# A change to a kernel

A Trainium2 kernel in raw Bass. Each change is traced through the code before it is run; then its result is given, and at the end why.

## The inputs

From the reference program:

~~~python
D_MODEL = 1024
BATCH = 1
SEQ = 512
DEPTH = 2
GRID_W = 64
N_FOURIER_GROUPS = 4
FOURIER_GROUP_DIM = 128
D_FOURIER = N_FOURIER_GROUPS * FOURIER_GROUP_DIM
N_Q_HEADS = 8
N_KV_HEADS = 2
HEAD_DIM = 64
D_ATTN = N_Q_HEADS * HEAD_DIM
D_KV = N_KV_HEADS * HEAD_DIM
ROPE_AXIS_DIM = HEAD_DIM // 2
ROPE_THETA = 10000.0
Q_BLOCK = 128
D_GATE = D_MODEL
SPLITS = [D_FOURIER,
          D_FOURIER + D_ATTN,
          D_FOURIER + D_ATTN + D_KV,
          D_FOURIER + D_ATTN + 2 * D_KV,
          D_FOURIER + D_ATTN + 2 * D_KV + D_GATE]
D_IN_PROJ = D_FOURIER + D_ATTN + 2 * D_KV + 2 * D_GATE
PEER_HEADS = 8
PEER_N_KEYS = 128
PEER_N_EXPERTS = PEER_N_KEYS * PEER_N_KEYS
PEER_TOPK = 16
PEER_QUERY_DIM = 256
PEER_HALF = PEER_QUERY_DIM // 2
PEER_TOKEN_BLOCK = 128
DEEPNORM_ALPHA = (2.0 * DEPTH) ** 0.25
DEEPNORM_BETA = (8.0 * DEPTH) ** -0.25
LN_EPS = 1e-5
RMS_EPS = 1e-6
kernel_name = "hybrid_fnet_gqa_peer_deepnorm_encoder"
_drawn_inputs = setup_inputs
def setup_inputs(seed: int = 0) -> dict:
    key = jax.random.key(seed)
    ks = jax.random.split(key, 20)
    nrm = jax.random.normal
    f32 = jnp.float32
    x = nrm(ks[0], (BATCH, SEQ, D_MODEL), f32)
    ln0_g = 1.0 + 0.02 * nrm(ks[1], (D_MODEL,), f32)
    ln0_b = 0.02 * nrm(ks[2], (D_MODEL,), f32)
    w_in = nrm(ks[3], (DEPTH, D_MODEL, D_IN_PROJ), f32) * D_MODEL ** -0.5
    b_gate = 0.01 * nrm(ks[4], (DEPTH, 2, D_MODEL), f32)
    q_norm_g = 1.0 + 0.02 * nrm(ks[5], (DEPTH, HEAD_DIM), f32)
    k_norm_g = 1.0 + 0.02 * nrm(ks[6], (DEPTH, HEAD_DIM), f32)
    w_branch_fourier = nrm(ks[7], (DEPTH, D_FOURIER, D_MODEL), f32) * D_FOURIER ** -0.5
    w_branch_attn = nrm(ks[8], (DEPTH, D_ATTN, D_MODEL), f32) * D_ATTN ** -0.5
    w_out = nrm(ks[9], (DEPTH, D_MODEL, D_MODEL), f32) * (DEEPNORM_BETA * D_MODEL ** -0.5)
    ln1_g = 1.0 + 0.02 * nrm(ks[10], (DEPTH, D_MODEL), f32)
    ln1_b = 0.02 * nrm(ks[11], (DEPTH, D_MODEL), f32)
    peer_w_query = nrm(ks[12], (DEPTH, D_MODEL, PEER_HEADS * PEER_QUERY_DIM), f32) * D_MODEL ** -0.5
    peer_sub_keys = nrm(ks[13], (DEPTH, PEER_HEADS, 2, PEER_N_KEYS, PEER_HALF), f32) * PEER_HALF ** -0.5
    peer_u = nrm(ks[14], (DEPTH, PEER_N_EXPERTS, D_MODEL), f32) * D_MODEL ** -0.5
    peer_v = nrm(ks[15], (DEPTH, PEER_N_EXPERTS, D_MODEL), f32) * (DEEPNORM_BETA * PEER_HEADS ** -0.5)
    ln2_g = 1.0 + 0.02 * nrm(ks[16], (DEPTH, D_MODEL), f32)
    ln2_b = 0.02 * nrm(ks[17], (DEPTH, D_MODEL), f32)
    return {"x": x, "ln0_g": ln0_g, "ln0_b": ln0_b, "w_in": w_in, "b_gate": b_gate,
            "q_norm_g": q_norm_g, "k_norm_g": k_norm_g,
            "w_branch_fourier": w_branch_fourier, "w_branch_attn": w_branch_attn,
            "w_out": w_out, "ln1_g": ln1_g, "ln1_b": ln1_b,
            "peer_w_query": peer_w_query, "peer_sub_keys": peer_sub_keys,
            "peer_u": peer_u, "peer_v": peer_v, "ln2_g": ln2_g, "ln2_b": ln2_b}
def setup_inputs(seed=0):
    import zlib
    import numpy as np
    out = dict(_drawn_inputs(seed))
    spreads = {}
    factors = {'b_gate': 8.0, 'q_norm_g': 8.0, 'k_norm_g': 8.0}
    for name, (base, spread) in spreads.items():
        noise = np.random.default_rng([zlib.crc32(name.encode()), seed]).standard_normal(out[name].shape)
        drawn = base * np.exp(spread * noise) if base else spread * noise
        out[name] = __import__('jax').numpy.asarray(drawn.astype(out[name].dtype))
    for name, factor in factors.items():
        out[name] = (out[name] * factor).astype(out[name].dtype)
    return out
~~~

## The kernel

This version passes the check below. Parts that the changes do not touch are left out, as marked.

~~~python
from contextlib import ExitStack
import concourse.bass as bass
from concourse import mybir
F32 = mybir.dt.float32
F32R = mybir.dt.float32r
F16 = mybir.dt.float16
U32 = mybir.dt.uint32
ALU = mybir.AluOpType
ACT = mybir.ActivationFunctionType
AX_X = mybir.AxisListType.X
P = 128
S, D, DEPTH = 512, 1024, 2
TB, KD = S // P, D // P
# ... lines 14 to 16 left out
NORMED = HEADS + KV_HEADS
QKV = (HEADS + 2 * KV_HEADS) * HD
RH, KEYS, TOPK = 8, 128, 16
ALPHA = (2.0 * DEPTH) ** 0.25
LN_EPS, RMS_EPS = 1e-5, 1e-6
SCALE = float(HD) ** -0.5
LOWEST = -3.0e38
GATE_SCALE = 2.0 ** 15
# ... lines 25 to 30 left out
P_Q, P_XF, P_KV, P_DFT = 0, 2, 4, 5
P_GF, P_WF, P_GA, P_WA, P_OUT = 6, 10, 12, 16, 18
P_QUERY, P_TAB = 22, 30
NP = P_TAB + 4 * NG
EG = 14
E_BEFORE = 12
# ... lines 37 to 66 left out
C_IDENT, C_IOTA, C_DFT, C_COS, C_SIN = 0, 128, 256, 512, 768
N_CONST = 1024
class Tally:
    def __init__(self, sem, pre, per):
        self.sem, self.pre, self.per = sem, pre, per
    def at(self, layer, n):
        return self.pre + layer * self.per + n
class Chain:
    def __init__(self, eng, sem, base):
        self.eng, self.sem, self.base, self.n = eng, sem, base, 0
    def mark(self, ins):
        self.n += 1
        ins.then_inc(self.sem, 1)
        return self.n
    def wait(self, n=None):
        self.eng.wait_ge(self.sem, self.base + (self.n if n is None else n))
# ... lines 83 to 85 left out
def build(nc, x, stream, keys, ln0, ln1, ln2, qk_gain, gate_bias, consts, out):
    ctx = ExitStack()
    with ctx:
        def sb(name, shape, dt=F32):
            return ctx.enter_context(nc.sbuf_tensor(name, shape, dt))
        def sem(name):
            return ctx.enter_context(nc.semaphore(name))
        def tally(name, pre, per):
            return Tally(sem(name), pre, per)
        X = sb("X", [P, TB, D])
        XTh = sb("XTh", [P, KD, S], F32R)
        XTl = sb("XTl", [P, KD, S], F32R)
# ... lines 98 to 100 left out
        C = sb("C", [P, N_CONST])
        LNP = sb("LNP", [P, 2, D])
        QKG = sb("QKG", [P, 2, HD])
        GB = sb("GB", [P, 2, KD])
        stats = sb("stats", [P, TB, 2, 6])
        mv = sb("mv", [P, TB, 2])
        rs = sb("rs", [P, 4, TB * NORMED])
# ... lines 108 to 193 left out
        Wh = [overlay(f"Wh{i}", kib, [P, CG, S], F32R) for i, kib in enumerate((16, 0))]
        Wl = [overlay(f"Wl{i}", kib, [P, CG, S], F32R) for i, kib in enumerate((32, 8))]
        gate = [overlay(f"gate{i}", kib, [P, S, CG]) for i, kib in enumerate((80, 56))]
        acts_in = [overlay(f"acts_in{i}", 72 - 8 * i, [P, CG, S]) for i in range(2)]
        bank = [ctx.enter_context(nc.psum_tensor(f"bank{i}", [P, S], F32)) for i in range(8)]
        early_acts = nc.dram_tensor("early_acts", [EG * CG, P, S], F32, kind="Internal").ap()
        dense = nc.dram_tensor("dense_gates", [NG, P, S, CG], F32, kind="Internal").ap()
        landed = [sem(f"landed{i}") for i in range(LANDINGS)]
        high_part = tally("high_part", 0, 2 * (NS - A_PIECES - 2 * SG))
        high_within = tally("high_within", 0, 2 * A_PIECES)
# ... lines 204 to 209 stand in the diff
        key_in = tally("key_in", 0, 16)
        x_normed = tally("x_normed", TB, 2 * TB)
        xt_bank = tally("xt_bank", TB, 4 * TB)
        xt_high = tally("xt_high", TB, 4 * TB)
        xt_low = tally("xt_low", TB, 4 * TB)
        root_in = tally("root_in", 2, 6)
        root_out = tally("root_out", 2, 6)
# ... lines 217 to 296 left out
        gate_tail = tally("gate_tail", 0, 2)
        acc_zero = tally("acc_zero", 0, 1)
# ... lines 299 to 306 stand in the diff
        went_on = sem("went_on")
        FILL = [("gf", m) for m in range(KD)] + [("wf", m) for m in range(KD)] + [("ga", m) for m in range(KD)]
# ... lines 309 to 348 left out
        TURN_LOW, TURN_HIGH = [0, 1, 2, 3], [4, 5, 6, 7]
        TURN_WITHIN = {(1, 1): 2, (0, 2): 3}
# ... lines 351 to 354 left out
        def _(sp):
            flat = stream.rearrange("l n p w -> (l n) p w")
            for s in range(LANDINGS):
# ... lines 358 to 367 stand in the diff
                        sp.wait_ge(split.sem, r * (2 * LANDINGS) + 2 * (s - LANDINGS + 1 + ahead))
                        sp.dma_start(landing[s][:], flat[r * LANDINGS + s]).then_inc(landed[s], 16)
            def wide_rows(l, n):
                quarters = flat[l * NP + P_OUT + 2 * n:l * NP + P_OUT + 2 * n + 2]
                for s in range(LANDINGS):
                    sp.wait_ge(split.sem, split.at(l, 2 * (P_OUT + 2 * n + s - LANDINGS + 1)))
                    sp.dma_start(landing[s][:].rearrange("p (c w) -> p c w", c=2),
                                 quarters[:, :, s * PIECE // 2:(s + 1) * PIECE // 2].rearrange("c p w -> p c w")
                                 ).then_inc(landed[s], 16)
            def seven_pieces(l):
                def up_piece(k, s):
                    n = S_FIRST + 2 * k + s
                    sp.wait_ge(split.sem, split.at(l, 2 * (n - LANDINGS + 1)))
                    sp.dma_start(landing[s][:], flat[4 * k + (l * NP + P_UV + 4 + 2 * s)]).then_inc(landed[s], 16)
                def down_piece(k, s):
                    sp.dma_start(vraw[s][:].rearrange("p c w -> p (c w)"),
                                 flat[4 * k + (l * NP + P_UV + 5 + 2 * s)]).then_inc(v_landed[s].sem, 16)
                def plain_piece(n, s, piece):
                    sp.wait_ge(split.sem, split.at(l, 2 * (n + s - LANDINGS + 1)))
                    sp.dma_start(landing[s][:], flat[l * NP + piece]).then_inc(landed[s], 16)
# ... lines 388 to 391 left out
                for s in range(2):
                    sp.wait_ge(spilled[s].sem, spilled[s].at(l, 16 * (S // 64)))
                sp.wait_ge(gate_tail.sem, gate_tail.at(l, 2))
                for s in range(2):
                    down_piece(0, s)
                with sp.Fori(0, SG - 1) as k:
                    up_piece(k + 1, 0)
                    up_piece(k + 1, 1)
                    sp.wait_ge(v_low.sem, v_low.at(l, 7 * k + (P4 + 1)))
                    down_piece(k + 1, 0)
                    sp.wait_ge(v_low.sem, v_low.at(l, 7 * k + 7))
# ... lines 403 to 408 left out
            for l in range(DEPTH):
# ... lines 410 to 412 left out
                    wide_rows(l, n)
                rounds((l * NP + P_OUT + 4) // LANDINGS, (l * NP + P_VA) // LANDINGS, fewer)
# ... lines 415 to 427 stand in the diff
                return x[:, h * PIECE // 2:(h + 1) * PIECE // 2]
            def by_chunks(x, h):
                return x[:].rearrange("p (c h w) -> p h c w", c=2, h=2)[:, h]
# ... lines 431 to 437 stand in the diff
                    pool.sem_inc(went_on, 1)
                    for h in range(2):
                        if sevens is not None:
                            pool.wait_ge(seven_done.sem, seven_done.at(l, sevens[s][h]))
# ... lines 442 to 447 stand in the diff
                for s in range(LANDINGS):
                    pool.wait_ge(landed[s], 16)
# ... lines 450 to 455 stand in the diff
                    pool.sem_inc(went_on, 1)
                    for h in range(2):
                        pool.wait_ge(high_within.sem, high_within.at(l, r * (2 * LANDINGS) + (2 * s + h + 1 - 2 * A_FIRST)))
                        low_half(s, h)
            def seven_lows(l, k):
# ... lines 461 to 464 left out
                def down_low(i):
                    pool.wait_ge(v_high.sem, v_high.at(l, 7 * k + (i + 1)))
                    nc.gpsimd.tensor_tensor(unit(part_l, i), block_of(*UNIT_BLOCK[i]), unit(part_h, i).bitcast(F32),
                                            ALU.subtract).then_inc(v_low.sem, 1)
                def table_sum(n, lows, out, left, right):
# ... lines 470 to 472 left out
                    nc.gpsimd.tensor_tensor(block_of(*out), block_of(*left), block_of(*right),
                                            ALU.subtract).then_inc(t_added.sem, 1)
                b11, b12, b21, b22 = (0, 0), (0, 1), (1, 0), (1, 1)
                pool.sem_inc(went_on, 1)
# ... lines 477 to 489 left out
            def pieces_of(l):
                with pool.Fori(1, P_OUT // LANDINGS) as r:
                    split_round(l, r, 0)
                for n in range(2):
                    split_round(l, P_OUT // LANDINGS + n, 0, by_chunks)
                for s in range(LANDINGS):
                    for h in range(2):
                        pool.sem_inc(went_on, 1)
                        pool.wait_ge(high_part.sem, high_part.at(l, 2 * (P_QUERY + s) + h + 1))
                        low_half(s, h)
                with pool.Fori(P_QUERY // LANDINGS + 1, A_FIRST // LANDINGS) as r:
                    split_round(l, r, 0)
# ... lines 502 to 505 left out
                split_round(l, S_DOWN // LANDINGS, A_PIECES + 2 * SG, in_two,
                            [[7 * SG - 7 + (P4 + 1), 7 * SG - 7 + (P7 + 1)], [7 * SG, 7 * SG]])
                with pool.Fori(S_DOWN // LANDINGS + 1, NS // LANDINGS) as r:
                    split_round(l, r, A_PIECES + 2 * SG)
# ... lines 510 to 520 stand in the diff
                act.wait_ge(root_in.sem, count)
                nc.scalar.activation(rs[:, 1, cols], rs[:, 0, cols], ACT.Sqrt).then_inc(root_out.sem, 1)
            def xt_parts(tbs, banks, at, order=by_block):
                for i, (tb, h) in enumerate(order(tbs)):
                    act.wait_ge(xt_bank.sem, at(i + 1))
                    nc.scalar.copy(XTh[:, 4 * h:4 * h + 4, tb * P:(tb + 1) * P],
# ... lines 527 to 542 stand in the diff
                act.dma_start(LNP[:], ln1[l].partition_broadcast(P)).then_inc(ln_in.sem, 16)
                act.dma_start(QKG[:], qk_gain[l].partition_broadcast(P)).then_inc(par_in.sem, 16)
                act.dma_start(GB[:], gate_bias[l]).then_inc(par_in.sem, 16)
                for tb in range(TB):
                    act.wait_ge(used.sem, used.at(l, P_Q + 2))
                    nc.scalar.copy(qkv[:, tb, 0:S], bank[tb][:]).then_inc(q_copied.sem, 1)
                root(root_in.at(l, 1), slice(0, TB * HEADS))
                for c in range(GROUPS):
                    act.wait_ge(used.sem, used.at(l, P_XF + c // 2 + 1))
                    nc.scalar.copy(xfT[:, c, :], bank[XF_BANK[c]][:]).then_inc(xf_copied.sem, 1)
                for h in range(2):
                    act.wait_ge(used.sem, used.at(l, P_KV + 1))
                    nc.scalar.copy(qkv[:, 2 * h:2 * h + 2, S:QKV],
# ... lines 556 to 563 left out
                for g in range(GROUPS):
# ... lines 565 to 571 left out
                    nc.scalar.copy(sines[:, g, :], bank[SIN_BANK[g]][:, 0:HALF]).then_inc(sines_copied.sem, 1)
                def fill_gates(u):
                    for i, (kind, m) in enumerate(FILL):
# ... lines 575 to 577 left out
                        dst, w, done = (Gf, 0, gatef) if kind == "gf" else (Ga, 1, gatea)
                        nc.scalar.activation(dst[:, m, :], bank[6 + i % 2][:], ACT.Sigmoid,
                                             bias=GB[:, w, m:m + 1]).then_inc(done.sem, 1)
                def stack_copy(i):
                    act.wait_ge(qk_turned.sem, qk_turned.at(l, i + 1))
                    dst = stacked(i)
                    nc.scalar.copy(dst, bank[i % 6][0:dst.shape[0], :]).then_inc(qk_copied.sem, 1)
# ... lines 585 to 611 left out
                for u in range(32):
# ... lines 613 to 615 left out
                    nc.scalar.activation(prob[:, u % 2, :], bank[u % 2][:], ACT.Exp, bias=att[:, 1, u:u + 1],
                                         scale=SCALE, accum_out=att[:, 2, u:u + 1]).then_inc(exped.sem, 1)
# ... lines 618 to 698 left out
                for tb in range(TB):
                    act.wait_ge(route_turned.sem, route_turned.at(l, tb + 1))
                    ts = slice(tb * P, (tb + 1) * P)
# ... lines 702 to 704 left out
                    nc.scalar.activation(wth[:, ts], bank[4 + tb][:, 2 * P:3 * P], ACT.Copy,
                                         scale=GATE_SCALE).then_inc(w_split.sem, 1)
                early_piece(E_BEFORE - 1, 0, True)
                high_ahead(0, E_BEFORE + 1)
                def gate_block(b):
                    for k in range(2):
                        act.wait_ge(spilled[k].sem, spilled[k].at(l, 16 * b))
                        for q in range(8):
                            act.wait_ge(gated.sem, gated.at(l, 16 * b + (8 * k + q + 1)))
                            dst = spill[:, k, :, 4 * q:4 * q + 4, :].rearrange("p g t j -> p t g j")
# ... lines 715 to 724 left out
                def early_half(b, c):
                    slot = (2 * E_BEFORE + c) % 4
                    piece = E_BEFORE + c // 2
# ... lines 728 to 783 left out
                def seven_group(k, par, last):
                    def multiplied(n):
                        return seven_done.sem, seven_done.at(l, 7 * k + n)
                    def added(n):
# ... lines 788 to 850 left out
                for par in range(2):
                    down_highs(EG - 2 + par, par, (used.sem, used.at(l, S_DOWN + 2 * (EG - 2 + par))), None)
# ... lines 853 to 862 stand in the diff
            def inv_root(ch, n_out, cols):
                v, r0 = rs[:, 2, cols], rs[:, 1, cols]
                a, r = rs[:, 0, cols], rs[:, 3, cols]
                nc.vector.reciprocal(a, v).then_inc(root_in.sem, 1)
                dve.wait_ge(root_out.sem, n_out)
                ch.link(nc.vector.scalar_tensor_tensor(out=a, in0=v, scalar=-0.5, in1=r0, op0=ALU.mult, op1=ALU.mult))
                ch.link(nc.vector.tensor_tensor(a, a, r0, ALU.mult))
# ... lines 870 to 876 stand in the diff
                    ch.mark(nc.vector.bn_aggr(mv[:, tb, :], stats[:, tb, :, :].rearrange("p a b -> p (a b)")))
# ... lines 878 to 909 stand in the diff
                for i, (tb, h) in enumerate(order(tbs)):
                    dve.wait_ge(xt_high.sem, at(i + 1))
                    part = XTh[:, 4 * h:4 * h + 4, tb * P:(tb + 1) * P].bitcast(F32)
                    nc.vector.tensor_tensor(XTl[:, 4 * h:4 * h + 4, tb * P:(tb + 1) * P],
                                            bank[banks[i]][:].rearrange("p (k t) -> p k t", k=4),
                                            part, ALU.subtract).then_inc(xt_low.sem, 1)
            pre = Chain(dve, dve_step, 0)
            for pair in range(2):
                for tb in (2 * pair, 2 * pair + 1):
# ... lines 919 to 927 stand in the diff
            with dve.Fori(0, DEPTH) as l:
                dve.sem_clear(dve_step)
                ch = Chain(dve, dve_step, 0)
                def gained(w):
                    g4 = QKG[:, w, :].rearrange("p (r c d) -> p r c d", r=2, c=2)
                    cos_g, sin_g = tables[:, w, 0, :, :], tables[:, w, 1, :, :]
                    ch.mark(nc.vector.tensor_tensor(cos_g, cos, QKG[:, w, :].unsqueeze(1).broadcast_to([P, TB, HD]),
                                                    ALU.mult))
                    for c in range(2):
                        half = [x.rearrange("p t (r c d) -> p t r c d", r=2, c=2)[:, :, :, c, :] for x in (sin_g, sin)]
                        ch.mark(nc.vector.tensor_tensor(
                            half[0], half[1], g4[:, :, 1 - c, :].unsqueeze(1).broadcast_to([P, TB, 2, HD // 4]), ALU.mult))
                def norm_heads(a, b, first, turn, n_root):
# ... lines 941 to 1038 left out
                for u in range(32):
# ... lines 1040 to 1045 left out
                    nc.vector.tensor_scalar(prob[:, u % 2, :], prob[:, u % 2, :], attr[:, u:u + 1], None,
                                            ALU.mult).then_inc(prob_ready.sem, 1)
                    if u in Y_UNITS:
                        g = Y_UNITS.index(u)
                        dve.wait_ge(y_high.sem, y_high.at(l, g + 1))
                        nc.vector.tensor_tensor(yTl[:, g, :], yf[:, g, :], yTh[:, g, :].bitcast(F32),
                                                ALU.subtract).then_inc(y_low.sem, 1)
# ... lines 1053 to 1056 left out
                def mixed_rest(m):
                    dve.wait_ge(mixed_high.sem, mixed_high.at(l, m + 1))
                    nc.vector.tensor_tensor(XTl[:, m, :], bank[m % 4][:], XTh[:, m, :].bitcast(F32),
                                            ALU.subtract).then_inc(mixed_low.sem, 1)
                dve.wait_ge(yf_gated.sem, yf_gated.at(l, KD))
                for m in range(KD):
# ... lines 1063 to 1065 left out
                    nc.vector.tensor_tensor(mix, mix, Ga[:, m, :], ALU.mult).then_inc(ya_gated.sem, 1)
                    dve.wait_ge(ya_gated.sem, ya_gated.at(l, m + 1))
                    nc.vector.tensor_tensor(mix, mix, Gf[:, m, :], ALU.add).then_inc(mixed.sem, 1)
# ... lines 1069 to 1071 left out
                for tb in range(TB):
                    dve.wait_ge(*first_ready(l, tb))
                    xs = X[:, tb, 0:S]
                    nc.vector.scalar_tensor_tensor(out=xs, in0=xs, scalar=ALPHA, in1=bank[4 + tb][:],
                                                   op0=ALU.mult, op1=ALU.add).then_inc(resid.sem, 1)
                    dve.wait_ge(resid.sem, resid.at(l, tb + 1))
                    half_stats(ch, tb, 0)
                for pair in range(2):
                    for tb in (2 * pair, 2 * pair + 1):
                        dve.wait_ge(*rows_ready(l, 0, tb, P_OUT + 4))
                        xs = X[:, tb, S:D]
                        nc.vector.scalar_tensor_tensor(out=xs, in0=xs, scalar=ALPHA, in1=bank[tb][:],
# ... lines 1084 to 1090 stand in the diff
                    n0 = ch.n
                    for half in (0, 8):
                        for tb in range(TB):
                            ch.wait(ch.n - (TB - 1) if ch.n - n0 >= TB else n0)
                            ch.mark(nc.vector.max(vals(tb)[:, half:half + 8], scores(tb)))
                        for tb in range(TB):
                            ch.wait(ch.n - (TB - 1))
                            ch.mark(nc.vector.max_index(idx(tb)[:, half:half + 8], vals(tb)[:, half:half + 8],
                                                        scores(tb)))
                        if half == 0:
                            for tb in range(TB):
                                ch.wait(ch.n - (TB - 1))
                                ch.mark(nc.vector.match_replace(scores(tb), vals(tb)[:, 0:8], scores(tb), LOWEST))
                for h in range(RH):
                    dve.wait_ge(ks_copied.sem, ks_copied.at(l, h + 1))
                    dve.sem_inc(went_on, 1)
# ... lines 1107 to 1109 left out
                    ch.wait()
                    for n in (1, 2, 3, 4, 0):
                        rows, wide = (1 << n if n < 4 else 1), TOPK >> n
# ... lines 1113 to 1120 left out
                    ch.wait()
                    dve.sem_inc(went_on, 1)
                    dve.wait_ge(head_cut.sem, head_cut.at(l, h + 1))
                    dve.sem_inc(went_on, 1)
                    best(LEVELS[-1] + 1, lambda tb: cand[:, tb, :], lambda tb: sv[:, tb, h, :],
                         lambda tb: pos[:, tb, h, :])
                ch.wait()
                s3 = sv[:].rearrange("p t h k -> p (t h) k")
                ch.link(nc.vector.tensor_copy(gsum[:, 0, :].unsqueeze(2), s3[:, :, 0:1]))
                nc.vector.tensor_tensor(s3, s3, gsum[:, 0, :].unsqueeze(2).broadcast_to([P, TB * RH, TOPK]),
                                        ALU.subtract).then_inc(sv_shifted.sem, 1)
# ... lines 1132 to 1167 left out
                for tb in range(TB):
                    dve.wait_ge(route_copied.sem, route_copied.at(l, tb + 1))
                    dve.wait_ge(w_split.sem, w_split.at(l, tb + 1))
                    ts = slice(tb * P, (tb + 1) * P)
# ... lines 1172 to 1317 left out
                def gather_seven(group, half, step):
                    dst, j = [(x12, 0), (x21, 0), (x12, 1), (x21, 1), (x22, 0), (x22, 1)][2 * step + half]
                    dve.wait_ge(seven_added.sem, seven_added.at(l, 7 * SG))
                    dve.wait_ge(y_added.sem, y_added.at(l, 4 * group + (2 * half + 1)))
                    nc.vector.tensor_tensor(dst[:, j, :], dst[:, j, :], acc[:, j, :], ALU.add).then_inc(acc_step.sem, 1)
# ... lines 1323 to 1344 left out
                def last_half(tb, h):
# ... lines 1346 to 1351 left out
                    rows = bank[2 * tb + h][:]
                    nc.vector.tensor_tensor(rows, X[:, tb, h * S:(h + 1) * S], rows, ALU.add).then_inc(y_resid.sem, 1)
# ... lines 1354 to 1359 left out
                        last_stats(tb, h, 2 * h + tb + 1)
                norm_root(ch, 0, root_out.at(l, 5), ln_in.at(l, 32))
# ... lines 1362 to 1370 stand in the diff
                for tb in (2, 3):
                    with dve.If_lt(dve.to_reg(l), DEPTH - 1):
                        low_parts([tb - 2], TURN_LOW[2 * tb - 4:2 * tb - 2], lambda n: xt_high.at(l, 3 * TB + 2 * tb - 4 + n))
# ... lines 1374 to 1387 stand in the diff
                nc.tensor.matmul(dst, sth, mvh, start=first, stop=False)
                nc.tensor.matmul(dst, sth, mvl, start=False, stop=False)
                return nc.tensor.matmul(dst, stl, mvh, start=False, stop=last)
            def turn_x(tbs, banks, normed, low=None, order=by_block):
                for i, (tb, h) in enumerate(order(tbs)):
                    if h == 0:
                        pe.wait_ge(x_normed.sem, normed(tb + 1))
                    if low is not None:
                        pe.wait_ge(xt_low.sem, low(i))
                    for k in range(4):
                        c = 4 * h + k
                        ins = nc.tensor.transpose(bank[banks[i]][:, k * P:(k + 1) * P],
# ... lines 1400 to 1406 stand in the diff
                    pe.wait_ge(split.sem, split.at(l, 2 * n + (half + 1)))
                    return part_h[slot], part_l[slot]
                def columns(n, banks, kc, movh, movl):
                    for c, b in enumerate(banks):
                        if c % (len(banks) // 2) == 0:
                            ph, pl = piece(n, n % 2, c // (len(banks) // 2))
                        for k in range(kc):
                            w = slice((c * kc + k) * P, (c * kc + k + 1) * P)
# ... lines 1415 to 1434 stand in the diff
                    columns(P_XF + n, [bank[XF_BANK[2 * n]], bank[XF_BANK[2 * n + 1]]], KD, XTh, XTl)
                for tb in range(TB):
                    pe.wait_ge(q_copied.sem, q_copied.at(l, tb // 2 + 1))
                    for k in range(KD):
                        if k % (KD // 2) == 0:
                            ph, pl = piece(P_KV, P_KV % 2, k // (KD // 2))
                        ts, w = slice(tb * P, (tb + 1) * P), slice(k * 256, (k + 1) * 256)
# ... lines 1442 to 1447 stand in the diff
                                           dft[:, 0:P], start=True, stop=True)
                ins.then_inc(chan_done.sem, 1)
                pe.wait_ge(q_copied.sem, q_copied.at(l, TB))
# ... lines 1451 to 1458 left out
                ph, pl = piece(P_DFT, P_DFT % 2, 1)
# ... lines 1460 to 1497 left out
                def filler():
                    n = P_GF
                    for i, (kind, m) in enumerate(FILL):
# ... lines 1501 to 1507 left out
                        if m % (per // 2) == 0:
                            ph, pl = piece(n, n % 2, m % per // (per // 2))
# ... lines 1510 to 1564 left out
                for m in range(KD):
                    n = P_WA + m // 4
                    if m % 2 == 0:
                        ph, pl = piece(n, n % 2, m % 4 // 2)
# ... lines 1569 to 1575 left out
                def out_rows(dst, n, tb, midway=None):
                    ph, pl = piece(P_OUT + n, (P_OUT + n) % 2)
                    ph, pl = [x[:].rearrange("p (c k w) -> p c k w", c=2, k=4) for x in (ph, pl)]
                    for k in range(4):
# ... lines 1580 to 1583 left out
                        kk = n % 2 * 4 + k
                        if n < 2 and tb == 0:
                            pe.wait_ge(mixed_low.sem, mixed_low.at(l, kk + 1))
                        ts = slice(tb * P, (tb + 1) * P)
# ... lines 1588 to 1607 left out
                for pair in range(2):
                    if pair == 1:
                        turn_x([3], [6, 7], lambda n: x_normed.at(l, n), lambda i: xt_low.at(l, TB + i + 3))
                    for h in range(2):
                        if pair == 0 and h == 1:
                            pe.wait_ge(resid.sem, resid.at(l, 4 + TB))
                        ts = slice(pair * 2 * P, (pair + 1) * 2 * P)
                        for f in range(2):
                            ph, pl = piece(P_QUERY + h, (P_QUERY + h) % 2, f)
# ... lines 1617 to 1673 left out
                def dense_gates(b, first):
                    for q in range(16):
# ... lines 1676 to 1679 left out
                        for t in range(4):
                            dst = bank[4 + q % 4][:, t * P:(t + 1) * P]
# ... lines 1682 to 1694 left out
                def up(half, n, slot, bank_free):
                    for c in (2 * half, 2 * half + 1):
                        ph, pl = piece(n, slot, c % 2)
# ... lines 1698 to 1703 left out
                def weighed_rows(dst, wh, wl, n, slot, tb, before_last=None):
                    ph, pl = piece(n, slot)
                    for c in range(CG):
# ... lines 1707 to 1710 left out
                        ts, w = slice(tb * P, (tb + 1) * P), slice(c * S, (c + 1) * S)
# ... lines 1712 to 1726 left out
                def seven_products(k, par, i):
# ... lines 1728 to 1730 left out
                    for j in range(2):
                        ts = slice(j * P, (j + 1) * P)
# ... lines 1733 to 1784 left out
def shape_tables():
# ... lines 1786 to 1801 left out
    scale = 1.0 / np.sqrt(float(S * P))
    pos_dft = np.zeros((P, PIECE))
    for a in range(2):
        rows = b[a * P:(a + 1) * P]
# ... lines 1806 to 1817 left out
    consts, pos_dft = shape_tables()
# ... lines 1819 to 1865 left out
~~~

## The check

Each version is built for the chip and then run in the instruction-level simulator with its race detector on. The run must end, and the outputs must be finite and agree with the reference within bounds. A version can fail by a data race, a semaphore race, a deadlock, NaN or inf, wrong values, a read of memory that it has not written, or a refusal by the build. The simulator fills memory that was never written with NaN and refuses most reads of bytes that still belong to an earlier tile.

## Change 1, to the kernel above

~~~diff
--- before.py
+++ after.py
@@ -204,6 +204,8 @@
         split = tally("split", 0, 2 * NS)
         used = tally("used", 0, NS)
         x_in = [sem(f"x_in{tb}") for tb in range(TB)]
+        gains_in = sem("gains_in")
+        ident_in = sem("ident_in")
         const_in = sem("const_in")
         ln_in = tally("ln_in", 16, 32)
         par_in = tally("par_in", 0, 32)
@@ -299,8 +301,11 @@
         acc_step = tally("acc_step", 0, 6)
         first_halves = tally("first_halves", 0, 3)
         y_resid = tally("y_resid", 0, 2 * TB)
+        x_banked = sem("x_banked")
+        rooted = tally("rooted", 1, 1)
         x_centred = sem("x_centred")
         x_scaled = sem("x_scaled")
+        x_last = sem("x_last")
         x_out = sem("x_out")
         out_done = sem("out_done")
         dve_step = sem("dve_step")
@@ -358,10 +363,11 @@
                 for tb in (2 * s, 2 * s + 1):
                     sp.dma_start(X[:, tb, :], x[tb * P:(tb + 1) * P]).then_inc(x_in[tb], 16)
                 if s == 0:
-                    sp.dma_start(LNP[:], ln0.partition_broadcast(P)).then_inc(ln_in.sem, 16)
+                    sp.dma_start(LNP[:, 0:1], ln0[0:1].partition_broadcast(P)).then_inc(gains_in, 16)
+                    sp.dma_start(C[:, 0:C_IOTA], consts[:, 0:C_IOTA]).then_inc(ident_in, 16)
+                    sp.dma_start(LNP[:, 1:2], ln0[1:2].partition_broadcast(P)).then_inc(ln_in.sem, 16)
                 sp.dma_start(landing[s][:], flat[s]).then_inc(landed[s], 16)
-                if s == 0:
-                    sp.dma_start(C[:], consts).then_inc(const_in, 16)
+            sp.dma_start(C[:, C_IOTA:], consts[:, C_IOTA:]).then_inc(const_in, 16)
             def rounds(first, end, ahead):
                 with sp.Fori(first, end) as r:
                     for s in range(LANDINGS):
@@ -415,13 +421,13 @@
                 seven_pieces(l)
                 rounds((l * NP + P_VA) // LANDINGS, (l * NP + P_UV) // LANDINGS, fewer + (S_DOWN + 4 - P_VA))
                 begin = (l + 1) * NP // LANDINGS
-            for tb in range(TB):
-                if tb < TB - 1:
-                    sp.wait_ge(x_out, tb + 1)
-                else:
-                    sp.wait_ge(x_normed.sem, x_normed.at(DEPTH - 1, TB + 1))
+            for tb, added in enumerate((1, 2, 4)):
+                sp.wait_ge(x_out, added)
                 sp.dma_start(out[tb * P:(tb + 1) * P], X[:, tb, :]).then_inc(out_done, 16)
-            sp.wait_ge(out_done, 16 * TB)
+            sp.wait_ge(x_last, 1)
+            sp.dma_start(out[3 * P:4 * P, 0:S], X[:, 3, 0:S]).then_inc(out_done, 16)
+            sp.wait_ge(out_done, 16 * (TB + 1))
+        TAIL_ROWS = [(0, slice(0, D)), (1, slice(0, D)), (2, slice(0, S)), (2, slice(S, D))]
         @block.gpsimd
         def _(pool):
             def in_two(x, h):
@@ -431,7 +437,7 @@
             def low_half(s, h, halves=in_two):
                 nc.gpsimd.tensor_tensor(halves(part_l[s], h), halves(landing[s], h), halves(part_h[s], h).bitcast(F32),
                                         ALU.subtract).then_inc(split.sem, 1)
-            def split_round(l, r, skipped, halves=in_two, sevens=None):
+            def split_round(l, r, skipped, halves=in_two, sevens=None, last_after=None):
                 for s in range(LANDINGS):
                     pool.wait_ge(landed[s], l * (8 * NS) + (r * 16 + 16))
                     pool.wait_ge(used.sem, used.at(l, r * LANDINGS + (s - SPLITS + 1)))
@@ -442,6 +448,8 @@
                         nc.gpsimd.tensor_scalar(halves(part_h[s], h), halves(landing[s], h), 1.0, 0.0, ALU.mult,
                                                 ALU.add).then_inc(high_part.sem, 1)
                         pool.wait_ge(high_part.sem, high_part.at(l, r * (2 * LANDINGS) + (2 * (s - skipped) + h + 1)))
+                        if (s, h) == (1, 1) and last_after is not None:
+                            pool.wait_ge(rooted.sem, last_after)
                         low_half(s, h, halves)
             def first_round():
                 pool.wait_ge(x_normed.sem, 2)
@@ -450,6 +458,8 @@
                     pool.sem_inc(went_on, 1)
                     for h in range(2):
                         pool.wait_ge(high_part.sem, 2 * s + h + 1)
+                        if (s, h) == (1, 1):
+                            pool.wait_ge(rooted.sem, 1)
                         low_half(s, h)
             def low_round(l, r):
                 for s in range(LANDINGS):
@@ -510,11 +520,11 @@
             first_round()
             pieces_of(0)
             with pool.Fori(1, DEPTH) as l:
-                split_round(l, 0, 0)
+                split_round(l, 0, 0, last_after=rooted.at(l, 0))
                 pieces_of(l)
-            for tb in range(TB - 1):
-                pool.wait_ge(x_scaled, tb + 1)
-                nc.gpsimd.tensor_tensor(X[:, tb, :], X[:, tb, :], LNP[:, 1, :], ALU.add).then_inc(x_out, 1)
+            for n, (tb, w) in enumerate(TAIL_ROWS):
+                pool.wait_ge(x_scaled, n + 1)
+                nc.gpsimd.tensor_tensor(X[:, tb, w], X[:, tb, w], LNP[:, 1, w], ALU.add).then_inc(x_out, 1)
         @block.scalar
         def _(act):
             def root(count, cols):
@@ -527,16 +537,25 @@
                                    bank[banks[i]][:].rearrange("p (k t) -> p k t", k=4)).then_inc(xt_high.sem, 1)
             for k in range(2):
                 act.sem_inc(spilled[k].sem, 16)
+            def scaled_rows(tb, w, n_centred):
+                act.wait_ge(x_centred, n_centred)
+                nc.scalar.activation(X[:, tb, w], X[:, tb, w], ACT.Copy, scale=rs[:, 3, tb:tb + 1]).then_inc(x_scaled, 1)
             def first_highs(s):
                 act.wait_ge(landed[s], 16)
                 for h in range(2):
                     w = slice(h * PIECE // 2, (h + 1) * PIECE // 2)
                     nc.scalar.copy(part_h[s][:, w], landing[s][:, w]).then_inc(high_part.sem, 1)
+            def row_to_banks(tb):
+                act.wait_ge(x_in[tb], 16)
+                for h in range(2):
+                    nc.scalar.copy(bank[2 * tb + h][:], X[:, tb, h * S:(h + 1) * S]).then_inc(x_banked, 1)
             root(1, slice(0, 2))
             first_highs(0)
             xt_parts([0, 1], TURN_LOW, lambda n: n)
             first_highs(1)
+            row_to_banks(2)
             root(2, slice(2, 4))
+            row_to_banks(3)
             with act.Fori(0, DEPTH) as l:
                 xt_parts([2, 3], TURN_HIGH, lambda n: xt_bank.at(l, n))
                 act.wait_ge(x_normed.sem, x_normed.at(l, 0))
@@ -853,10 +872,14 @@
                 root(root_in.at(l, 5), slice(0, 2))
                 with act.If_lt(act.to_reg(l), DEPTH - 1):
                     xt_parts([0, 1], TURN_LOW, lambda n: xt_bank.at(l, 3 * TB + n))
+                with act.If_eq(act.to_reg(l), DEPTH - 1):
+                    for tb in range(2):
+                        scaled_rows(tb, slice(0, D), 2 * tb + 2)
                 root(root_in.at(l, 6), slice(2, 4))
-            for tb in range(TB - 1):
-                act.wait_ge(x_centred, tb + 1)
-                nc.scalar.activation(X[:, tb, :], X[:, tb, :], ACT.Copy, scale=rs[:, 3, tb:tb + 1]).then_inc(x_scaled, 1)
+            for h in range(2):
+                scaled_rows(2, slice(h * S, (h + 1) * S), 4 + h + 1)
+            act.wait_ge(x_last, 2)
+            act.dma_start(out[3 * P:4 * P, S:D], X[:, 3, S:D]).then_inc(out_done, 16)
         @block.vector
         def _(dve):
             dve.sem_inc(seven_added.sem, 7)
@@ -870,7 +893,7 @@
                 ch.link(nc.vector.scalar_tensor_tensor(out=r, in0=a, scalar=1.5, in1=r0, op0=ALU.add, op1=ALU.mult))
             def half_stats(ch, tb, h, rows=None):
                 ch.mark(nc.vector.bn_stats(stats[:, tb, h, :], X[:, tb, h * S:(h + 1) * S] if rows is None else rows))
-            def norm_root(ch, pair, n_root, n_par):
+            def norm_root(ch, pair, n_root, n_par=None):
                 ch.wait()
                 cols = slice(2 * pair, 2 * pair + 2)
                 for tb in (2 * pair, 2 * pair + 1):
@@ -878,32 +901,42 @@
                 ch.wait()
                 ch.link(nc.vector.tensor_scalar(rs[:, 2, cols], mv[:, cols, 1], LN_EPS, None, ALU.add))
                 inv_root(ch, n_root, cols)
-                dve.wait_ge(ln_in.sem, n_par)
-                dve.sem_inc(went_on, 1)
-            def centred(ch, tb, to_x):
-                halves = [(bank[2 * tb + h][:], slice(h * S, (h + 1) * S)) for h in range(2)]
-                for rows, w in halves:
-                    ch.mark(nc.vector.scalar_tensor_tensor(out=X[:, tb, w] if to_x else rows, in0=rows,
-                                                           scalar=mv[:, tb, 0:1], in1=LNP[:, 0, w],
-                                                           op0=ALU.subtract, op1=ALU.mult))
-                ch.wait()
-                return halves
+                if n_par is not None:
+                    dve.wait_ge(ln_in.sem, n_par)
+                    dve.sem_inc(went_on, 1)
+            def banks_of(tb):
+                return [(bank[2 * tb + h][:], slice(h * S, (h + 1) * S)) for h in range(2)]
+            def centre(dst, rows, tb, w):
+                return nc.vector.scalar_tensor_tensor(out=dst, in0=rows, scalar=mv[:, tb, 0:1], in1=LNP[:, 0, w],
+                                                      op0=ALU.subtract, op1=ALU.mult)
+            def scale_and_shift(rows, tb, w):
+                return nc.vector.scalar_tensor_tensor(out=X[:, tb, w], in0=rows, scalar=rs[:, 3, tb:tb + 1],
+                                                      in1=LNP[:, 1, w], op0=ALU.mult, op1=ALU.add)
             def normed_banks(ch, tbs):
                 for tb in tbs:
-                    for rows, w in centred(ch, tb, False):
-                        ins = nc.vector.scalar_tensor_tensor(out=X[:, tb, w], in0=rows, scalar=rs[:, 3, tb:tb + 1],
-                                                             in1=LNP[:, 1, w], op0=ALU.mult, op1=ALU.add)
+                    for rows, w in banks_of(tb):
+                        ch.mark(centre(rows, rows, tb, w))
+                    ch.wait()
+                    for rows, w in banks_of(tb):
+                        ins = scale_and_shift(rows, tb, w)
                     ins.then_inc(x_normed.sem, 1)
-            def centred_rows(ch, tbs):
+            def centred_rows(tbs):
                 for tb in tbs:
-                    centred(ch, tb, True)
-                    dve.sem_inc(x_centred, 1)
-            def layer_norm(ch, pair, n_root, n_par):
-                norm_root(ch, pair, n_root, n_par)
-                for tb in (2 * pair, 2 * pair + 1):
+                    for rows, w in banks_of(tb):
+                        centre(X[:, tb, w], rows, tb, w).then_inc(x_centred, 1)
+            def last_rows(ch, tb):
+                for rows, w in banks_of(tb):
+                    ch.mark(centre(rows, rows, tb, w))
+                ch.wait()
+                for rows, w in banks_of(tb):
+                    scale_and_shift(rows, tb, w).then_inc(x_last, 1)
+            def normed_rows(ch, tbs, bias_in=None):
+                for tb in tbs:
                     xb = X[:, tb, :]
                     ch.link(nc.vector.scalar_tensor_tensor(out=xb, in0=xb, scalar=mv[:, tb, 0:1], in1=LNP[:, 0, :],
                                                            op0=ALU.subtract, op1=ALU.mult))
+                    if bias_in is not None:
+                        dve.wait_ge(ln_in.sem, bias_in)
                     nc.vector.scalar_tensor_tensor(out=xb, in0=xb, scalar=rs[:, 3, tb:tb + 1], in1=LNP[:, 1, :],
                                                    op0=ALU.mult, op1=ALU.add).then_inc(x_normed.sem, 1)
             def low_parts(tbs, banks, at, order=by_block):
@@ -919,9 +952,15 @@
                     dve.wait_ge(x_in[tb], 16)
                     half_stats(pre, tb, 0)
                     half_stats(pre, tb, 1)
-                layer_norm(pre, pair, pair + 1, 16)
+                norm_root(pre, pair, pair + 1)
                 if pair == 0:
+                    dve.wait_ge(gains_in, 16)
+                    normed_rows(pre, (0, 1), 16)
                     low_parts([0, 1], TURN_LOW, lambda n: n)
+            dve.sem_inc(rooted.sem, 1)
+            for tb in (2, 3):
+                dve.wait_ge(x_banked, 2 * (tb - 1))
+                normed_banks(pre, (tb,))
             low_parts([2, 3], TURN_HIGH, lambda n: xt_high.at(0, n))
             dve.wait_ge(const_in, 16)
             pre.link(nc.vector.tensor_copy(iota2[:], iota.unsqueeze(2).broadcast_to([P, KEYS, 2])))
@@ -1084,7 +1123,8 @@
                                                        op0=ALU.mult, op1=ALU.add).then_inc(resid.sem, 1)
                         dve.wait_ge(resid.sem, resid.at(l, 4 + tb + 1))
                         half_stats(ch, tb, 1)
-                    layer_norm(ch, pair, root_out.at(l, 3 + pair), ln_in.at(l, 16))
+                    norm_root(ch, pair, root_out.at(l, 3 + pair), ln_in.at(l, 16))
+                    normed_rows(ch, (2 * pair, 2 * pair + 1))
                     low_parts([2 * pair, 2 * pair + 1], [4, 5, 6, 7], lambda n: xt_high.at(l, TB + TB * pair + n),
                               by_half if pair == 0 else by_block)
                 def best(width, scores, vals, idx):
@@ -1362,9 +1402,9 @@
                 steps = ch.n
                 with dve.If_lt(dve.to_reg(l), DEPTH - 1):
                     normed_banks(ch, (0, 1))
-                ch.n = steps
                 with dve.If_eq(dve.to_reg(l), DEPTH - 1):
-                    centred_rows(ch, (0, 1))
+                    centred_rows((0, 1))
+                    dve.sem_inc(dve_step, ch.n - steps)
                 for tb in (2, 3):
                     last_half(tb, 0)
                     last_stats(tb, 0, tb + 3)
@@ -1374,14 +1414,15 @@
                     last_half(tb, 1)
                     last_stats(tb, 1, tb + 5)
                 norm_root(ch, 1, root_out.at(l, 6), ln_in.at(l, 32))
+                dve.sem_inc(rooted.sem, 1)
                 steps = ch.n
                 with dve.If_lt(dve.to_reg(l), DEPTH - 1):
                     normed_banks(ch, (2, 3))
                     low_parts([2, 3], TURN_HIGH, lambda n: xt_high.at(l, 4 * TB + n))
                 ch.n = steps
                 with dve.If_eq(dve.to_reg(l), DEPTH - 1):
-                    centred_rows(ch, (2,))
-                    normed_banks(ch, (3,))
+                    centred_rows((2,))
+                    last_rows(ch, 3)
         @block.tensor
         def _(pe):
             def product(dst, sth, stl, mvh, mvl, first, last):
@@ -1400,7 +1441,7 @@
                                                   X[:, tb, c * P:(c + 1) * P], ident)
                     ins.then_inc(xt_bank.sem, 1)
             pe.sem_inc(seven_done.sem, 1)
-            pe.wait_ge(const_in, 16)
+            pe.wait_ge(ident_in, 16)
             turn_x([0, 1], TURN_LOW, lambda n: n)
             with pe.Fori(0, DEPTH) as l:
                 def piece(n, slot, half=0):
@@ -1415,20 +1456,24 @@
                             ins = product(b[:], ph[:, w], pl[:, w], movh[:, k, :], movl[:, k, :],
                                           k == 0, k == kc - 1)
                     ins.then_inc(used.sem, 1)
-                for pair in range(2):
+                def by_rows(a):
+                    return [(tb, k) for tb in (a, a + 1) for k in range(4)]
+                def by_piece_halves(a):
+                    return [(tb, 2 * h + k) for h in range(2) for tb in (a, a + 1) for k in range(2)]
+                for pair, steps in enumerate((by_piece_halves(0), by_rows(2))):
                     for n in range(2):
                         ph, pl = piece(P_Q + n, (P_Q + n) % 2)
-                        for tb in (2 * pair, 2 * pair + 1):
-                            pe.wait_ge(xt_low.sem, xt_low.at(l, 2 * tb + 1 + n - TB))
-                            for k in range(4):
-                                if k == 2:
-                                    piece(P_Q + n, (P_Q + n) % 2, 1)
-                                if k == 2 and (n, tb) in TURN_WITHIN:
-                                    rows = TURN_WITHIN[n, tb]
-                                    turn_x([rows], TURN_HIGH[2 * rows - 4:2 * rows - 2], lambda m: x_normed.at(l, m - TB))
-                                kk, ts, w = 4 * n + k, slice(tb * P, (tb + 1) * P), slice(k * S, (k + 1) * S)
-                                ins = product(bank[tb][:], XTh[:, kk, ts], XTl[:, kk, ts], ph[:, w], pl[:, w],
-                                              kk == 0, kk == KD - 1)
+                        for tb, k in steps:
+                            if k == 0:
+                                pe.wait_ge(xt_low.sem, xt_low.at(l, 2 * tb + 1 + n - TB))
+                            if k == 2:
+                                piece(P_Q + n, (P_Q + n) % 2, 1)
+                            if k == 2 and (n, tb) in TURN_WITHIN:
+                                rows = TURN_WITHIN[n, tb]
+                                turn_x([rows], TURN_HIGH[2 * rows - 4:2 * rows - 2], lambda m: x_normed.at(l, m - TB))
+                            kk, ts, w = 4 * n + k, slice(tb * P, (tb + 1) * P), slice(k * S, (k + 1) * S)
+                            ins = product(bank[tb][:], XTh[:, kk, ts], XTl[:, kk, ts], ph[:, w], pl[:, w],
+                                          kk == 0, kk == KD - 1)
                         if pair == 1:
                             ins.then_inc(used.sem, 1)
                 for n in range(2):
@@ -1442,6 +1487,7 @@
                         ins = product(bank[tb // 2][:, (tb % 2) * 256:(tb % 2 + 1) * 256], XTh[:, k, ts],
                                       XTl[:, k, ts], ph[:, w], pl[:, w], k == 0, k == KD - 1)
                 ins.then_inc(used.sem, 1)
+                pe.wait_ge(const_in, 16)
                 pe.wait_ge(xf_copied.sem, xf_copied.at(l, GROUPS))
                 for g in range(GROUPS):
                     ins = nc.tensor.matmul(bank[CHAN_BANK[0]][0:1, g * P:(g + 1) * P], xfT[:, g, HALF:HALF + 1],
~~~

### Trace

1. Hunks in diff order.
- Semaphores: `gains_in`, `ident_in`, `x_banked`, `rooted` (pre 1, per 1), `x_last`.
- SP start: `LNP` loads as two rows on `gains_in` and `ln_in`; `C[:, 0:128]` on `ident_in`, the rest on `const_in`, after both landings.
- SP end: `x_out` thresholds 1, 2, 4; row 3 leaves in halves; `out_done` total 80. `TAIL_ROWS` added.
- Pool: `rooted` waits before `low_half(1, 1)`; four tail adds on `X`.
- Act: `scaled_rows`, `row_to_banks` (banks 4..7), an `If_eq` block, one output DMA.
- DVE: `norm_root` with optional wait, `normed_rows`, `centre`, `centred_rows`, `last_rows`, a `sem_inc` on `dve_step`, `rooted` increments.
- PE: `ident_in` first, `const_in` later; the P_Q loop reordered over banks 0..3.

2. Gains and bias. `LNP[:, 0:1]` is [P,1,D], matching `ln0[0:1]` broadcast. DVE waits `gains_in` 16, and `normed_rows(pre, (0, 1), 16)` waits `ln_in` 16 before reading `LNP[:, 1, :]`. `ln_in` still gets 16 before the loop, so `pre`=16 holds. Rows 2 and 3 come later on DVE, after both waits. Could Act's `LNP` reload overtake them? It waits for `x_normed.at(0, 0)` = 4, reached only when all four rows are normed. Closed.

3. Constants. The split is 0:128 and 128:1024, covering all of `C`. The first PE read is `ident`, inside 0:128, after `ident_in`. DVE waits `const_in` before `iota`, and cos and sin come later on that engine. PE's P_Q, P_XF and P_KV products use `XTh`, `XTl` and pieces only; the first printed `dft` read follows the new `pe.wait_ge(const_in, 16)`. Inside the Fori that wait is met again at 16, with no clear. Closed as far as printed.

4. Rows 2 and 3 at the start. Act waits `x_in[2]`, copies `X[:,2]` into banks 4 and 5 (`x_banked` 2), roots, then copies `X[:,3]` into banks 6 and 7 (`x_banked` 4). DVE waits `2 * (tb - 1)` = 2 for row 2 and 4 for row 3, so it overwrites `X[:, tb]` only after Act has read it. Output is fp32, legal for ScalarE in PSUM.
Does PE meet those banks? The row 2 turn uses `TURN_HIGH[0:2]` = banks 4 and 5 after `x_normed` 3; the row 3 turn uses banks 6 and 7 after `x_normed` 4. Each increment sits on the last DVE op reading those banks, and the Trainium skill describes the VectorE queue as strict FIFO. While DVE uses 4 and 5, Act may write 6 and 7: different banks, so no collision by the PSUM page. Closed.

5. Deadlock at the start? Act: root 1, `first_highs(0)`, `xt_parts([0,1])`, `first_highs(1)`, `row_to_banks(2)`, root 2, `row_to_banks(3)`. DVE: pair 0 stats, root_out 1, rows 0 and 1, `low_parts` (needs xt_high 1..4), pair 1 stats, root_out 2. PE turns rows 0 and 1 after `x_normed` 1 and 2. Act's root 2 needs `root_in` 2, which DVE gives after `xt_high` 4, and Act passed that point earlier. No cycle.

6. `rooted`. DVE raises it to 1 before waiting on `x_banked`. Pool's `first_round` waits 1 before piece 1's second low half. PE needs split 4 at n=1, k=2, before turning row 2; DVE's increment needs neither that split nor that turn.
In layer 1 the threshold is `rooted.at(1, 0)` = 2, given by DVE at layer 0's end after `norm_root(ch, 1, ...)`. That root needs Act's root 6, which follows `xt_parts([0,1])`, fed by PE's end-of-layer turns. These belong to layer 0 and precede PE's layer 1 piece waits. SP cannot overwrite landing 1 early either, since it waits on `split`. Closed.

7. The P_Q loop. `by_piece_halves(0)` gives (0,0),(0,1),(1,0),(1,1),(0,2),(0,3),(1,2),(1,3). `by_rows(2)` gives row 2 k=0..3, then row 3. Each tb meets k=0 first, so its `xt_low` wait comes before its products. Layer 0: tb 0 waits 1 (n=0) and 2 (n=1); tb 1 waits 3 and 4.
Bank 1 is now written earlier: is it free? It held row 0's second transpose, whose low part is increment 2, and tb 1 waits 3. Interleaved groups are in banks 0 and 1, separate zero regions, so `start` at kk=0 of one does not clear the other. Each row still sums kk 0..7 once. Every k=2 step waits for the second half of its piece.
Turn keys: (1,1) occurs once at k=2 in pair 0, (0,2) once in pair 1. Row 2's product wait, `xt_low` 5, follows its turn. `used` rises once per n in pair 1, after the last product. Closed.

8. `dve_step` at the layer end. `steps = ch.n`; tracing the less-than branch adds 2 marks for each of rows 0 and 1, so `ch.n` = steps+4. The equality branch now makes no marks and does `sem_inc(dve_step, 4)`. Could that cover an unfinished mark? `norm_root` ends through `ch.link` in `inv_root`; the body of `link` is left out, but the dependent root arithmetic relies on its wait. The value before the branch is then steps, and both paths continue at steps+4. At the second branch `ch.n = steps` is restored, and `last_rows` marks two, reaching exactly steps+2 in layer 1. Closed.

9. Final rows 0 to 2. `centre` raises `x_centred` to 1,2 (row 0), 3,4 (row 1), 5,6 (row 2). Act waits 2 and 4 for whole rows 0 and 1, then 5 and 6 for the halves of row 2. `x_scaled` becomes 1..4; Pool's waits n+1 match `TAIL_ROWS`; `x_out` becomes 1..4; SP waits 1, 2, 4.
The scale `rs[:, 3, tb]` was settled before DVE issued `centre`. The later pair 1 root writes columns 2:4 only, so Act's reads of columns 0 and 1 are safe. Pool's `LNP[:, 1, w]` is ordered through DVE's `ln_in` wait. Pool touches SBUF only.
Does Act's `If_eq` block hold back root 6 in a cycle? DVE raises `x_centred` to 4 right after root_out 5, before the row 2 and 3 work. No cycle.

10. Final row 3. Marks on the bank 6 and 7 centring are waited on before `scale_and_shift`. `x_last` 1 covers columns 0:512, read by SP; `x_last` 2 covers 512:1024, read by Act. DVE writing the second half while SP reads the first is disjoint. `out_done` receives 3+1 DMAs from SP and 1 from Act, 80, equal to `16 * (TB + 1)`. Two queues share the semaphore, but only the full total is awaited, so early engine completions cannot pass it. The dropped `x_normed` increment had as its printed last-layer reader SP's wait, also removed.

11. Weighing. No printed access lacks an order. The riskiest new access is Act's use of banks 4..7 and reading of `X` before DVE overwrites it, closed by `dve.wait_ge(x_banked, 2 * (tb - 1))` and PE's `x_normed` wait. The next is the `dve_step` balance, closed by the increment of 4. Left-out users of `C` and the body of `link` leave some doubt. The forecast is that the version passes.

Verdict before the run: it passes the check (chance of passing: 88 in 100).

### Result

The version passed the check.

## Why change 1 passed

A near version failed with a data race:

~~~text
RaceCondition: Single-core race (core 0)
READ(stats) without proper synchronization with prior op WRITE(stats) which is DVE instruction #2088, but this READ is only synchronized with DVE instructions through #2087.
Prior Instruction I-6386 : DVE BNStats wait:S[y_resid]>=R[DVE_tmp_3546] out=[dt.float32@stats_set+42:[[48, 128], [1, 6]]] in=[dt.float32@bank7_set:[[512, 128], [1, 512]]]  update:S[dve_step]++1
Current Instruction I-6389 : DVE BNStatsAggregate out=[dt.float32@mv_set+6:[[8, 128], [1, 2]]] in=[dt.float32@stats_set+36:[[48, 128], [1, 12]]]  update:S[dve_step]++1
~~~

From that version to this one:

~~~diff
--- before.py
+++ after.py
@@ -1403,7 +1403,7 @@
                 with dve.If_lt(dve.to_reg(l), DEPTH - 1):
                     normed_banks(ch, (0, 1))
-                ch.n = steps
                 with dve.If_eq(dve.to_reg(l), DEPTH - 1):
                     centred_rows((0, 1))
+                    dve.sem_inc(dve_step, ch.n - steps)
                 for tb in (2, 3):
                     last_half(tb, 0)
~~~

The delicate place is the count of `dve_step` after the first layer-end branch. In layer 0 `normed_banks(ch, (0, 1))` runs and makes four real increments. In the last layer `centred_rows((0, 1))` runs instead, and it now increments `x_centred` and no longer marks the chain. `dve.sem_inc(dve_step, ch.n - steps)` adds the missing 4 there, and `ch.n` stays at steps+4, so both layers agree with one number.

The near version kept `ch.n = steps` and had no such increment. That fits the last layer, but in layer 0 the semaphore is 4 ahead of `ch.n`. Every later `ch.wait()` before the next `sem_clear` is then 4 too low. The message shows the effect: BNStats I-6386 writes `stats_set+42`, row 3's second half from `bank7_set`, and BNStatsAggregate I-6389 reads row 3's 12 values from `stats_set+36`. The opening `ch.wait()` of `norm_root(ch, 1, ...)` should cover that write, but it can pass without it. The failing trip is likely layer 0; the message does not name it.

The rule is in the code: the Python counter from which later wait thresholds are taken must equal the increments made on the path taken, wherever a wait before the next `sem_clear` uses it. The Trainium skill's Vector engine page adds that the DRAIN does not make a same-engine read-after-write safe. It also reports that one intervening DVE op removed the staleness, and row 2's aggregate sits between, so harm on a chip is unclear and not run.

The trace in hindsight. The forecast was right. Step 8 decided it: it found the four marks of `normed_banks`, the `sem_inc` of 4 and the common value steps+4, which is exactly what the near version lacks. Recounted: `rooted.at(1, 0)` is 1+1 = 2, `x_centred` ends at 6, `x_scaled` and `x_out` at 4, and `out_done` at 16 times 5 = 80. The pass settles, for the simulator, the two doubts left open in step 11: the left-out body of `link`, on which step 8 rested, and the left-out users of `C`, on which step 3 rested.

To carry over. When a change takes semaphore marks out of one arm of a layer-dependent branch, count the real increments on each arm and compare both with the Python counter used for later waits. Here a counter right for the last layer left layer 0's waits 4 too low.
